# A change to a kernel

A Trainium2 kernel in raw Bass. Each change is traced through the code before it is run; then its result is given, and at the end why.

## The inputs

From the reference program:

~~~python
D_MODEL = 1024
BATCH = 1
SEQ = 1024
DEPTH = 1
CTX_LEN = 256
GRID_W = 64
D_F = D_MODEL // 2
N_FG = 4
FG = D_F // N_FG
D_M = D_MODEL // 2
N_H = 4
DH = D_M // N_H
CHUNK = 64
CONV_K = 3
N_GATE_KINDS = 4
FORGET_BIAS_LO = 3.0
FORGET_BIAS_HI = 6.0
N_BRANCH = 2
N_EXPERTS = 16
CAP_FACTOR = 2
D_FF_E = D_MODEL
EPS = 1e-6
OFF_F = 0
OFF_QK = OFF_F + D_F
OFF_V = OFF_QK + 2 * D_M
OFF_O = OFF_V + D_M
OFF_G = OFF_O + D_M
OFF_BR = OFF_G + N_GATE_KINDS * N_H
IN_COLS = OFF_BR + N_BRANCH * D_MODEL
D_G = D_MODEL // 4
N_GROUPS = 5
D_MIX = N_GROUPS * D_G
N_SUB = 4
HEAD_DIM = D_G // N_SUB
CONV_A = 3
CONV_D = 31
CHUNK_2 = 128
POOL_WINDOWS = (2, 4, 8, 16)
MEM_LEN = 256
LN_EPS = 1e-5
DEEPNORM_ALPHA = (2.0 * DEPTH) ** 0.25
DEEPNORM_BETA = (8.0 * DEPTH) ** -0.25
SPLIT_SIZES = (D_G, D_G, D_G, D_G, D_G, D_G, D_G, D_G, D_G, D_MIX)
D_IN = sum(SPLIT_SIZES)
SPLIT_OFFSETS = tuple(int(o) for o in np.cumsum(SPLIT_SIZES)[:-1])
_drawn_inputs = setup_inputs
def setup_inputs(seed=0):
    out = dict(first_inputs(seed))
    for name, value in second_inputs(seed + 1).items():
        if name != "x":
            out[name + "_2"] = value
    return out
def setup_inputs(seed=0):
    import zlib
    import numpy as np
    out = dict(_drawn_inputs(seed))
    spreads = {}
    factors = {'ctx': 7.316,
     'c_ctx': 6.714,
     'b_ada': 3.637,
     'g_norm1': 8.0,
     'g_norm2': 8.0,
     'g_final': 2.789,
     'mem_2': 4.315,
     'sg_ln_g_2': 29.144,
     'sg_ln_b_2': 29.714,
     'sg_b_2': 19.687,
     'pool_scale_2': 15.641,
     'cc_dw_b_2': 28.062,
     'cc_ln_g_2': 54.871,
     'cc_ln_b_2': 51.183,
     'w_kv_2': 3.981}
    for name, (base, spread) in spreads.items():
        noise = np.random.default_rng([zlib.crc32(name.encode()), seed]).standard_normal(out[name].shape)
        drawn = base * np.exp(spread * noise) if base else spread * noise
        out[name] = __import__('jax').numpy.asarray(drawn.astype(out[name].dtype))
    for name, factor in factors.items():
        out[name] = (out[name] * factor).astype(out[name].dtype)
    return out
~~~

## The kernel

This version passes the check below. Parts that the changes do not touch are left out, as marked.

~~~python
import math
import numpy as np
import concourse.bass as bass
from concourse import mybir
F32 = mybir.dt.float32
F32R = mybir.dt.float32r
U32 = mybir.dt.uint32
ALU = mybir.AluOpType
ACT = mybir.ActivationFunctionType
X = mybir.AxisListType.X
P = 128
D = 1024
KD = D // P
T = 1024
TT = T // P
# ... lines 16 to 30 left out
NE = 16
# ... lines 32 to 41 left out
QT_ = T // 4 + 1
# ... lines 43 to 51 left out
KINDS = {
# ... lines 53 to 59 left out
KIND_OF = {f"{what}_{kind}": kind for kind, names in KINDS.items() for what in names.split()}
KIND_OF |= {name: "evacuated" for name in "xm_ac xm_ctx gate_parts gate_rows v_rows xt_ac ot u aa_ac a5 pos qos memt k2 v2 lt vg yd yc apT xn_evac dg xa ba u2 xc q2".split()}
KIND_OF |= {name: "squares" for name in "squares squares2 squares3 csquares".split()}
KIND_OF |= {name: "scan_ac" for name in "dec e end".split()}
KIND_OF |= {name: "attention_ac" for name in "aexp csilu gsilu gh".split()}
KIND_OF |= {name: "step" for name in "ada_sum conv_sum cell_zero den norm1_rs norm2_rs norm3_rs af_max af_sum af_rs top_step g_stats g_aggr g_rs conv_a amax_raw arecip pool_step crs ln_step t2 mixb at x2t xr_ve".split()}
# ... lines 66 to 72 stand in the diff
class Signals:
    def __init__(self, nc):
# ... lines 75 to 83 left out
    def up(self, name, *event, by=1):
        kind = KIND_OF.get(name, name)
        value = self.now[kind] = self.now.get(kind, 0) + by
        if self.counting:
            self.values[(name, *event)] = self.values[name] = value
        return self.sem(name), by
    def landed(self, name, *event):
        return self.up(name, *event, by=16)
    def at(self, name, *event):
        if self.counting:
            return self.sem(name), 1
        return self.sem(name), self.values[(name, *event) if event else name]
class Banks:
    def __init__(self, at):
        self.at, self.of = at, {}
# ... lines 99 to 101 left out
    def take(self, fill, until, bank=None):
        if bank is None:
            bank = self.k % 8
            self.k += 1
        free, self.until[bank], self.of[fill] = self.until[bank], until, bank
        return bank, self.at(*free)
class Tensors:
    pass
def place(nc):
    t = Tensors()
    made = {}
    def sb(name, shape, dt=F32, at=None):
        nonlocal free
        size = 4 * math.prod(shape[1:])
        if at is None:
            at = free
        free = (at + size + 31) // 32 * 32
        made[name] = at
        return nc.alloc_sbuf_tensor_at(name, shape, dt, offset=at)
    free = (nc.sbuf_base + 31) // 32 * 32
    t.ident = sb("ident", [P, P])
    t.ones = sb("ones", [P, P])
# ... lines 124 to 133 left out
    t.ga1b = sb("ga1b", [P, D])
    t.ga2b = sb("ga2b", [P, D])
    t.mod1 = sb("mod1", [P, 4, KD])
    t.mod2 = sb("mod2", [P, 2, KD])
    t.small = sb("small", [P, 64])
    t.group_sum = sb("group_sum", [P, NE])
# ... lines 140 to 143 left out
    t.wslot = [sb(f"wslot{s}", [P, KD * 512]) for s in range(3)]
    slots = made["wslot0"]
    t.half = [t.wslot[n // 2][:, (n % 2) * 2048:(n % 2) * 2048 + 2048] for n in range(6)]
# ... lines 147 to 161 left out
    t.silu_pad = sb("silu_padded", [P, KD, 32])
# ... lines 163 to 169 stand in the diff
    t.cacc2 = sb("conv_acc_ctx", [P, NCTX])
# ... lines 171 to 178 left out
    t.dec_end = [sb(f"dec_end{d}", [P, NH, 1]) for d in range(2)]
# ... lines 180 to 185 stand in the diff
    xh = made["XT_hi"]
# ... lines 187 to 191 left out
    t.FTH = sb("FT_hi", [P, NH, T], F32R, at=slots + 2 * 16384)
# ... lines 193 to 199 stand in the diff
    behind_mg = free
    t.s1 = [sb(f"gate_f{n}", [P, 512]) for n in range(2)]
    t.tmp = [sb(f"attn_tmp{n}", [P, 512], at=None if n else behind_mg) for n in range(2)]
    t.wr = sb("w_router", [P, KD, 32])
# ... lines 204 to 207 left out
    t.af = sb("affinity", [P, 4, 64], at=made["params1"])
# ... lines 209 to 211 left out
    t.MH = sb("merged_hi", [P, KD, T], F32R, at=xh)
    t.ML = [sb(f"merged_lo{n}", [P, 4, T], F32R, at=a) for n, a in enumerate((mix, mg_b))]
    t.WH = [sb(f"w_out_hi{n}", [P, KD, 512], F32R, at=a) for n, a in enumerate((slots + 2 * 16384, mix + 16384))]
    t.WL = [sb(f"w_out_lo{n}", [P, KD, 512], F32R, at=slots + 16384 * n) for n in range(2)]
# ... lines 216 to 219 left out
    t.xm = sb("expert_x_mod", [P, KD, P])
    t.xh = sb("expert_xT_hi", [P, KD, P], F32R)
    t.xlo = sb("expert_xT_lo", [P, KD, P], F32R)
# ... lines 223 to 254 left out
    t.ln_mv = sb("ln_mv", [P, TT, 2])
    t.ln_sd = sb("ln_sd", [P, TT, 1])
    t.W1R = sb("w_out2_raw", [P, NMIX, 512], F32, at=w1)
    return t
def build(nc, A, C, out, scratch):
    t = place(nc)
    signals = Signals(nc)
    up, landed, at = signals.up, signals.landed, signals.at
    psum = [nc.alloc_psum_tensor(f"bank{b}", [P, BANK], F32) for b in range(8)]
    banks = Banks(at)
    take, bank_of = banks.take, banks.of
    rows_of = lambda ap: ap.rearrange("a (r p) -> (a r) p", p=P)
    row_of = lambda ap: ap.partition_broadcast(P).rearrange("p a n -> p (a n)")
    by_k = lambda ap: ap.rearrange("o (k p) n -> p (o k) n", p=P)
    w_ada, w_in, w_out, w_in2, w_out2 = (by_k(A[n]) for n in ("w_ada", "w_in", "w_out", "w_in_2", "w_out_2"))
    x_rows, ctx_rows = A["x"][0], A["ctx"][0]
    tile_of = lambda v, j: v[j * P:(j + 1) * P, :]
    xn_rows, x2_rows, xf_rows, ld_rows = (scratch[n] for n in ("xn", "x2", "xf", "ld"))
    out_rows = out.rearrange("b t n -> (b t) n")
    expert_w = A["experts"]
    as_cols = lambda s: s[:, :].rearrange("p (k n) -> p k n", k=KD)
    as_rows4 = lambda s: s.rearrange("p (k n) -> p k n", k=4)
    cols256 = lambda s: s.rearrange("p (k n) -> p k n", k=KD)
    halves = lambda n: slice(n * 512, (n + 1) * 512)
    blocks = lambda j: slice(j * P, (j + 1) * P)
# ... lines 280 to 299 left out
    MG = lambda k, cols: (MG_a if k < 4 else t.MG_b)[:, k % 4, cols]
    ML = lambda k, cols: t.ML[k // 4][:, k % 4, cols]
# ... lines 302 to 309 left out
    xn, junk2 = [t.FT[:, n, :] for n in range(3)], t.FT[:, 3, :]
# ... lines 311 to 315 left out
    af = t.af[:, :, :].rearrange("p j (h e) -> p j h e", h=2)[:, :, :, 0:NE]
    by_half = lambda v: v.rearrange("p (j h) a -> p j h a", h=2)
    LT = t.memory[:, :, :, :].rearrange("p a b n -> p (a b n)")
# ... lines 319 to 324 stand in the diff
    b2_raw = [t.half[0], t.half[1], t.half[4][:, 0:1024]]
    b2_at = lambda n: 2 if n == N_COLS + 2 else n % 2
    def b2_source(n):
        if n < N_COLS:
            return w_in2[:, :, 256 * B2_COLS[n]:256 * B2_COLS[n] + 256]
        k0, k1 = B2_ROWS[n - N_COLS]
# ... lines 331 to 351 left out
    XR = [t.XR_[:, j, :] for j in range(TT - 1)] + [t.memory[:, :, :, :].rearrange("p a b n -> p (a b n)")]
    lnr = [t.ga1b, t.ga2b]
# ... lines 354 to 363 left out
    def sync_program(sp):
# ... lines 365 to 386 left out
        for n, c in enumerate((OFF_QK, OFF_QK + 512, OFF_V)):
            sp.wait_ge(*at("ada_filled", n))
            sp.dma_start(as_cols(t.wslot[n]), w_in[:, :, c:c + 512]).then_inc(*landed(f"wslot{n}", "qk" if n < 2 else "v"))
        sp.wait_ge(*at("rows_turned", 2, KD - 1))
        sp.dma_start(RS, C["reset"]).then_inc(*landed("reset"))
        sp.dma_start(t.ga1b[:, :], row_of(A["b_ada"][:, 2 * D:3 * D])).then_inc(*landed("b_ada_rows", 0))
        sp.dma_start(t.ga2b[:, :], row_of(A["b_ada"][:, 5 * D:6 * D])).then_inc(*landed("b_ada_rows", 1))
# ... lines 394 to 407 left out
        for n in range(4):
            if n > 1:
                sp.wait_ge(*at("ada_half", n - 2))
            part, k0 = n // 2, 4 * (n % 2)
            sp.dma_start(ada_in_h[n % 2], w_ada[:, k0:k0 + 4, halves(4 + part)]).then_inc(*landed(f"ada_ring{n % 2}", n))
        sp.wait_ge(*at("ld_stored"))
        for d in range(2):
            sp.wait_ge(*at("qk_filled", 4 * d + 3, 768))
# ... lines 416 to 422 stand in the diff
        sp.wait_ge(*at("v_filled", NC - 1))
        sp.dma_start(as_cols(t.wslot[2]), w_in[:, :, OFF_O:OFF_O + 512]).then_inc(*landed("wslot2", "o"))
# ... lines 425 to 430 left out
        sp.dma_start(t.alt[:, :], C["alternating"]).then_inc(*landed("dft", 1))
        for n in range(12):
            if n > 1:
                sp.wait_ge(*at("ada_part", n - 2))
            sp.dma_start(ada_ring[n % 2], w_ada[:, :, 3 * D + 256 * n:3 * D + 256 * n + 256]).then_inc(*landed(f"ada_ring{n % 2}", 4 + n))
# ... lines 436 to 439 left out
        def branch_weights(name, tile):
            sp.dma_start(br_raw[name], A[f"branch_{name}"][tile, :, :].rearrange("p (k n) -> p k n", k=KD)).then_inc(*landed(f"half{BR[name]}", name, tile))
# ... lines 442 to 445 left out
        for tile in range(7):
            for m, name in enumerate("fm"):
                sp.wait_ge(*at("bg_filled", 2 * tile + 1, m))
# ... lines 449 to 457 stand in the diff
        for j in range(TT):
            sp.wait_ge(*at("x2", 1, j))
            sp.dma_start(tile_of(x2_rows, j), X2[:, j, :]).then_inc(*landed("x2_stored", j))
            if j > 0:
                sp.wait_ge(*at("xn", j - 1))
                sp.dma_start(tile_of(xn_rows, j - 1), xn[(j - 1) % 3]).then_inc(*landed(f"xn_stored{(j - 1) % 3}", j - 1))
        sp.wait_ge(*at("xn", TT - 1))
        sp.dma_start(tile_of(xn_rows, TT - 1), xn[(TT - 1) % 3]).then_inc(*landed(f"xn_stored{(TT - 1) % 3}", TT - 1))
        sp.wait_ge(*at("out_filled", 1, TT - 1))
        for n in range(N_UNITS):
            if n >= SLOTS:
                sp.wait_ge(*at("e_lo", n - SLOTS))
            sp.dma_start(t.half[n % SLOTS], expert_w[n // UNITS, n % UNITS, :, :]).then_inc(*landed(f"raw{n % SLOTS}", n))
# ... lines 471 to 473 left out
        sp.wait_ge(*at("scattered", NE - 1))
        for j in range(TT):
            sp.dma_start(XF[:, j, :], tile_of(x2_rows, j)).then_inc(*landed(f"rows{j}", "final"))
        for j in range(TT):
            sp.wait_ge(*at("xf", j))
            sp.dma_start(tile_of(xf_rows, j), XF[:, j, :]).then_inc(*landed("xf_stored", j))
        for n in range(2, N_COLS + 2):
            sp.wait_ge(*at("b2_filled", n - 2, 1, 1))
            sp.dma_start(b2_view(b2_raw, n), b2_source(n)).then_inc(*landed(f"b2_raw{n % 2}", n))
# ... lines 483 to 491 stand in the diff
            src, n = ((t.silu_rows, 16), (t.params1, 64), (t.params2, 72), (t.params3, 76))[i]
# ... lines 493 to 596 left out
                mm = pe.matmul(o, kw[d][:, h, :], t.V[:, c, h, :], start=True, stop=True)
            mm.then_inc(*up("added", s, d))
# ... lines 599 to 611 stand in the diff
        for bank in (0, 1, 4, 5):
            pe.wait_ge(*at(*banks.until[bank]))
# ... lines 614 to 661 left out
        for gi in range(NH):
# ... lines 663 to 666 left out
            for half in range(2):
                b, free = take(("u", gi, half), ("u", gi, half))
                pe.wait_ge(*free)
# ... lines 670 to 675 stand in the diff
        for j in range(16):
            mm = pe.matmul(psum[b][:, j:j + 1], ada_acc(j // 2)[:, blocks(j % 2)], t.ones[:, 0:1], start=True, stop=True)
# ... lines 678 to 696 left out
        b, free = take(("a5",), ("a5",))
# ... lines 698 to 718 left out
        for n in range(16):
            tile, half = n // 2, n % 2
            for m, name in enumerate("fm"):
# ... lines 722 to 725 left out
                product3(psum[b][:, :], br_hi[name], br_lo[name], 0, halves(half)).then_inc(*up("bg_filled", n, m))
            if half == 0:
                pe.wait_ge(*at("w_lo", "y", tile))
            for m, parts in enumerate((ft_parts, ot_parts)):
                b, free = take(("by", n, m), ("t1", n) if m == 0 else ("t2", n))
                pe.wait_ge(*free)
                for k in range(4):
# ... lines 733 to 735 left out
                    xh, xl = parts(k, halves(half))
                    pe.matmul(psum[b][:, :], wh, xh, start=k == 0, stop=False)
                    pe.matmul(psum[b][:, :], wh, xl, start=False, stop=False)
                    mm = pe.matmul(psum[b][:, :], wl, xh, start=False, stop=k == 3)
                mm.then_inc(*up("by_filled", n, m))
# ... lines 741 to 747 stand in the diff
                mm.then_inc(*up("xn_turned", j, half))
        def logits_part(half):
# ... lines 750 to 757 stand in the diff
                    k = 2 * g + n
                    mm = pe.matmul(psum[b][32 * g:32 * g + 32, :], t.wr[:, k, :], MG(k, halves(half)), start=n == 0, stop=n == 1, tile_position=(0, 32 * g))
            mm.then_inc(*up("lt_filled", half))
        for half in range(2):
            group = 1 if half else 4
            for j0 in range(0, TT, group):
# ... lines 764 to 768 left out
                for k in range(KD):
                    if j0 == 0:
                        pe.wait_ge(*at("wo_lo", half, k))
                        if half == 0:
                            pe.wait_ge(*at("ml", k))
                    for jj, bank in enumerate(taken):
                        js = blocks(j0 + jj)
                        pe.matmul(bank[:, :], t.MH[:, k, js], t.WH[half][:, k, :], start=k == 0, stop=False)
                        pe.matmul(bank[:, :], t.MH[:, k, js], t.WL[half][:, k, :], start=False, stop=False)
                        mm = pe.matmul(bank[:, :], ML(k, js), t.WH[half][:, k, :], start=False, stop=k == KD - 1)
# ... lines 779 to 781 left out
                    turn_rows(j0 - 2)
# ... lines 783 to 794 stand in the diff
        pe.wait_ge(*free)
        for j in range(4):
            mm = pe.transpose(psum[b][0:64, blocks(j)], t.af[:, j, :], t.ident[:, :])
# ... lines 798 to 814 left out
        b, free = take(("top",), ("top",))
        pe.wait_ge(*free)
        pe.wait_ge(*at("top_list"))
# ... lines 818 to 826 left out
        for event in banks.until:
            pe.wait_ge(*at(*event))
# ... lines 829 to 835 stand in the diff
        def turn_hidden(e, half):
# ... lines 837 to 842 left out
        def expert_product(n, bank, x_hi, x_lo):
# ... lines 844 to 846 left out
            for k in range(4):
                kk = 4 * part + k
                pe.matmul(bank[:, :], x_hi[:, kk, :], t.e_hi[r][:, k, :], start=kk == 0, stop=False)
                pe.matmul(bank[:, :], x_hi[:, kk, :], t.e_lo[r][:, k, :], start=False, stop=False)
                mm = pe.matmul(bank[:, :], x_lo[:, kk, :], t.e_hi[r][:, k, :], start=False, stop=kk == KD - 1)
# ... lines 852 to 860 stand in the diff
                    expert_product(n, psum[u // 2], t.xh, t.xlo)
                    if u == 5:
                        turn_hidden(e, 0)
                    if u == 7 and e + 1 < NE:
# ... lines 865 to 933 left out
        b, free = take(("sgw",), ("wt",))
# ... lines 935 to 1042 left out
    def scalar_program(ac):
        filled = lambda *fill: psum[bank_of[fill]]
# ... lines 1045 to 1096 left out
        for c, n in SPANS:
            ac.wait_ge(*at("gates_filled", c))
            ac.activation(G[:, c:c + n], filled("gates", c)[0:16, 0:n], ACT.Identity, bias=t.bgates[:, 0:1]).then_inc(*up("gate_rows", c))
        ac.wait_ge(*at("gates_ve", "abs"))
        ac.activation(WA, WA, ACT.Exp, scale=-1.0).then_inc(*up("gates_ac", "exp"))
        ac.wait_ge(*at("gates_ac", "exp"))
        ac.activation(WA, WA, ACT.Ln, bias=1.0).then_inc(*up("gates_ac", "ln"))
# ... lines 1104 to 1106 left out
        ac.activation(M, M, ACT.Exp, scale=-1.0, bias=t.lnscale[:, 0:1]).then_inc(*up("gates_ac", "m"))
# ... lines 1108 to 1121 left out
        def value_rows(j):
            ac.wait_ge(*at("v_filled", j))
            ac.copy(t.V[:, j, :, 0:DH], filled("v", j)[:, :].rearrange("p (h n) -> p h n", h=NH)).then_inc(*up("v_rows", j))
        for j in range(NC - 4):
            value_rows(j)
        ac.wait_ge(*at("qk_silu", 7))
# ... lines 1128 to 1134 stand in the diff
                ac.wait_ge(*at("ld_x"))
            if s == 1:
# ... lines 1137 to 1160 left out
        def split_pair(hi, raw, name, event):
            ac.wait_ge(*at(f"half{raw}", name, event) if name in "fm" else at(f"half{raw}", name))
            ac.copy(cols256(t.half_r[hi]), cols256(t.half[raw])).then_inc(*up("w_hi", name, event))
# ... lines 1164 to 1187 left out
        for i in range(0, 8, 2):
            pair, nt = i // 4, i % 4
            ac.wait_ge(*at("aa_filled", i))
            ac.copy(AA[:, nt, 2 * pair:2 * pair + 2, :], filled("aa", i)[:, :].rearrange("p (g n) -> p g n", g=2)).then_inc(*up("aa_ac", i))
        ac.wait_ge(*at("a5_filled"))
        ac.copy(t.A5[:, :], filled("a5")[0:1, :]).then_inc(*up("a5"))
        ac.wait_ge(*at("folded", 3))
        for gi in range(NH):
# ... lines 1196 to 1198 left out
            ac.copy(pos[gi % 2], filled("po", gi)[:, 0:QT_]).then_inc(*up("pos", gi))
            ac.wait_ge(*at("qo_filled", gi))
            ac.copy(qos[gi % 2], filled("qo", gi)[:, 0:QT_]).then_inc(*up("qos", gi))
            if gi == 0:
                ac.wait_ge(*at("mod2_filled"))
            if gi < 2:
                ac.copy(t.OTH[:, gi, :], t.OT[:, gi, :]).then_inc(*up("ot_hi", gi))
            else:
                ac.copy(ot_gap(gi, 0, T), t.OT[:, gi, :].rearrange("p (a n) -> p a n", a=4)).then_inc(*up("ot_hi", gi))
        ac.wait_ge(*at("qe_filled", 3))
        for gi in range(NH):
            ac.wait_ge(*at("ft", gi))
            ac.copy(t.FTH[:, gi, :], t.FT[:, gi, :]).then_inc(*up("ft_hi", gi))
        for n in range(16):
            for m, (name, dst) in enumerate((("f", t.s1[n % 2][:, :]), ("m", s2[n % 2]))):
                if n > 1:
                    ac.wait_ge(*at("merged", n - 2))
                ac.wait_ge(*at("bg_filled", n, m))
                ac.activation(dst, filled("bg", n, m)[:, :], ACT.Sigmoid).then_inc(*up("bg", n, m))
                if n % 2 and n < 15:
# ... lines 1219 to 1228 stand in the diff
            if j:
                ac.wait_ge(*at("squares2", j - 1))
            ac.activation(junk2, X2[:, j, :], ACT.Square, accum_out=t.small[:, j:j + 1]).then_inc(*up("squares2", j))
# ... lines 1232 to 1246 stand in the diff
        for j in range(TT):
            if j > 0:
                norm2(j - 1)
            if j > 1:
# ... lines 1251 to 1262 stand in the diff
        ac.dma_start(w_kv, by_k(A["w_kv_2"])).then_inc(*landed("w_kv"))
        ac.wait_ge(*at("af_sub"))
        ac.activation(af, af, ACT.Exp).then_inc(*up("af_exp"))
        def split_unit(n):
            r = n % SLOTS
            ac.wait_ge(*at(f"raw{r}", n))
            if n >= SLOTS:
                ac.wait_ge(*at("e_used", n - SLOTS))
            ac.copy(t.e_hi[r][:, :, :], e_raw[r]).then_inc(*up("e_hi", n))
# ... lines 1272 to 1275 left out
        for k2 in range(4):
            ac.wait_ge(*at("mem_turned", k2))
            ac.copy(memT[:, 2 * k2:2 * k2 + 2, :], filled("memt", k2)[:, :].rearrange("p (k n) -> p k n", k=2)).then_inc(*up("memt", k2))
        for tile in range(2):
            ac.wait_ge(*at("k2_filled", tile))
            ac.copy(t.K2T[:, tile, :], filled("k2", tile)[:, 0:MEM]).then_inc(*up("k2", tile))
        for m in range(2):
            ac.wait_ge(*at("v2_filled", m))
            ac.copy(t.V2[:, m, :], filled("v2", m)[:, 0:DG]).then_inc(*up("v2", m))
# ... lines 1285 to 1298 stand in the diff
                ac.wait_ge(*at("e_used", UNITS * e - 1))
            turned = psum[6 + half][:, :].rearrange("p (k n) -> p k n", k=4)
            ac.copy(t.hid_hi[:, 4 * half:4 * half + 4, :], turned).then_inc(*up("hid_hi", e, half))
        ac.wait_ge(*at("logits"))
        for n in range(3):
            ac.wait_ge(*at(f"xn_stored{n}"))
        ac.wait_ge(*at("top", "tokens"))
        split_x(0)
        for e in range(NE):
            for u in range(UNITS):
                if UNITS * e + u + AHEAD < N_UNITS:
                    split_unit(UNITS * e + u + AHEAD)
                if u in (1, 5):
                    half = u // 4
                    ac.wait_ge(*at("e_used", UNITS * e + u))
# ... lines 1314 to 1468 left out
    def vector_program(ve):
        filled = lambda *fill: psum[bank_of[fill]]
        def settle(ins, name, *event):
            ins.then_inc(*up(name, *event))
            ve.wait_ge(*at(name, *event))
# ... lines 1474 to 1504 left out
        for u in range(4):
# ... lines 1506 to 1514 left out
            scale = t.mod1[:, 0::2, ks]
# ... lines 1516 to 1553 left out
        def ada_half(n, ring, slot, acc, first_part):
            part, k0 = n // 2, 4 * (n % 2)
# ... lines 1556 to 1565 left out
        for tile in range(8):
# ... lines 1567 to 1592 left out
            if tile == 4:
                ve.wait_ge(*at("packed_turned"))
# ... lines 1595 to 1608 stand in the diff
            outputs = s >= 2
            for d in range(2):
# ... lines 1611 to 1660 left out
        for j in range(TT):
# ... lines 1662 to 1664 left out
            ve.wait_ge(*at("xh", j))
            js = slice(NCTX + j * P, NCTX + j * P + P)
            ve.tensor_tensor(t.XL_all[:, :, js], t.XT[:, :, js], t.XH[:, :, blocks(j)].bitcast(F32), ALU.subtract).then_inc(*up("xl", j))
# ... lines 1668 to 1671 left out
        def fold(gi):
# ... lines 1673 to 1675 left out
            ve.tensor_tensor(UO[:, gi, 1:512], t.uT[:, gi, 1:512], t.uT[:, gi, T - 1:512:-1], ALU.subtract).then_inc(*up("folded", gi))
        for n in range(5, 12):
            ada_part(n)
# ... lines 1679 to 1684 stand in the diff
        ve.scalar_tensor_tensor(t.mod2[:, 0, :], t.mod2[:, 0, :], 1.0, t.col1[:, 8:16], ALU.add, ALU.mult).then_inc(*up("mod2", "scale"))
        for n in range(2):
            ve.wait_ge(*at("ga2_filled", n))
            ve.tensor_tensor(t.ga2b[:, halves(n)], filled("ga2", n)[:, :], t.ga2b[:, halves(n)], ALU.add).then_inc(*up("ga2", n))
        def split_branch(name, tile):
            ve.wait_ge(*at("w_hi", name, tile))
            ve.tensor_tensor(br_lo[name], br_raw[name], br_hi[name].bitcast(F32), ALU.subtract).then_inc(*up("w_lo", name, tile))
# ... lines 1692 to 1697 left out
        def split_scan_out(h):
# ... lines 1699 to 1701 left out
            ve.tensor_tensor(by4(t.OTL), by4(t.OT), hi.bitcast(F32), ALU.subtract).then_inc(*up("ot_lo", h))
        ve.wait_ge(*at("aa_ve"))
        ve.wait_ge(*at("a5_filled"))
        for gi in range(NH):
# ... lines 1706 to 1711 left out
            ve.tensor_tensor(diff_p, even, pos[gi % 2], ALU.subtract).then_inc(*up("diff_p", gi))
# ... lines 1713 to 1721 left out
            ve.tensor_tensor(t.FT[:, gi, 2 * q + 1:3 * q], diff_p[:, 1:q], diff_q[:, 1:q], ALU.subtract).then_inc(*up("ft", gi))
# ... lines 1723 to 1725 left out
        for gi in range(NH):
# ... lines 1727 to 1733 stand in the diff
            ve.wait_ge(*at("bg", n, 1))
            ve.wait_ge(*at("by_filled", n, 0))
# ... lines 1736 to 1752 stand in the diff
            ve.wait_ge(*at("norm2_sd", j))
            settle(ve.reciprocal(t.small[:, 48 + j:49 + j], t.small[:, 32 + j:33 + j]), "norm2_rs", j)
            if j > 2:
# ... lines 1756 to 1766 stand in the diff
                    split_w_out(1, j)
                ve.wait_ge(*at("out_filled", half, j))
                ve.wait_ge(*at(f"rows{j}", "again"))
                settle(ve.tensor_tensor(t.tmp[j % 2][:, :], filled("out", half, j)[:, :], t.ga1b[:, halves(half)], ALU.mult), "x2t", half, j)
                o = X2[:, j, halves(half)]
                ve.tensor_tensor(o, o, t.tmp[j % 2][:, :], ALU.add).then_inc(*up("x2", half, j))
# ... lines 1773 to 1778 stand in the diff
        settle(ve.tensor_reduce(top.rearrange("p j h a -> p j (h a)"), lg, X, ALU.max), "af_max")
        ve.tensor_tensor(af, lg, top.to_broadcast([P, 4, 2, NE]), ALU.subtract).then_inc(*up("af_sub"))
        ve.wait_ge(*at("af_exp"))
        settle(ve.tensor_reduce(total.rearrange("p j h a -> p j (h a)"), af, X, ALU.add), "af_sum")
        settle(ve.reciprocal(total, total), "af_rs")
        ve.tensor_tensor(af, af, total.to_broadcast([P, 4, 2, NE]), ALU.mult).then_inc(*up("af"))
        ve.wait_ge(*at("af_turned"))
        settle(ve.tensor_copy(AT, filled("at")[0:64, :]), "at")
# ... lines 1787 to 1795 left out
        ve.tensor_scalar(t.idx_r[:, :], t.idx[:, ::-1], 512.0, None, ALU.add).then_inc(*up("top_list"))
# ... lines 1797 to 1802 left out
        ve.tensor_tensor(t.weight_of[:, :], first(0), other, ALU.max).then_inc(*up("top", "weights"))
        settle(ve.tensor_tensor(stays, first(0), other, ALU.is_ge), "top_step", CAP, 1)
        settle(ve.tensor_tensor(apart, first(1), t.pick[:, 3, :], ALU.subtract), "top_step", CAP, 2)
        settle(ve.tensor_tensor(apart, apart, stays, ALU.mult), "top_step", CAP, 3)
        ve.tensor_tensor(t.token_of[:, :], apart, t.pick[:, 3, :], ALU.add).then_inc(*up("top", "tokens"))
        def split_unit(n):
            r = n % SLOTS
# ... lines 1810 to 1817 stand in the diff
            ks = slice(4 * half, 4 * half + 4)
            ve.tensor_tensor(t.hid_lo[:, ks, :], turned, t.hid_hi[:, ks, :].bitcast(F32), ALU.subtract).then_inc(*up("hid_lo", e, half))
# ... lines 1820 to 1822 left out
        for e in range(NE):
            for u in range(UNITS):
                if UNITS * e + u + AHEAD < N_UNITS:
                    split_unit(UNITS * e + u + AHEAD)
                if u in (3, 7):
                    half = u // 4
                    ve.wait_ge(*at("e_used", UNITS * e + u))
# ... lines 1830 to 1832 left out
                    ve.tensor_tensor(t.hid[:, halves(half)], psum[u // 2][:, :], t.silu[:, half, :], ALU.mult).then_inc(*up("hid", e, half))
# ... lines 1834 to 1839 left out
                if u in (10, 11):
                    half = u - 10
                    ve.wait_ge(*at("e_used", UNITS * e + u))
# ... lines 1843 to 2006 left out
        for c in range(2 * len(GATED)):
# ... lines 2008 to 2019 left out
            ve.tensor_tensor(GL(tile, hs), tm[m], t.GH[:, tile, hs].bitcast(F32), ALU.subtract).then_inc(*up("gl", c))
# ... lines 2021 to 2030 left out
        for half in range(2):
            hs = halves(half)
            for j in range(TT):
# ... lines 2034 to 2037 left out
                if half == 0:
                    if j < 5:
                        ks = slice(2 * j, 2 * j + 2)
                        ve.wait_ge(*at("w1_hi", j))
                        ve.tensor_tensor(t.W1L[:, ks, :], t.W1R[:, ks, :], t.W1H[:, ks, :].bitcast(F32), ALU.subtract).then_inc(*up("w1_lo", j))
                    continue
# ... lines 2044 to 2056 stand in the diff
        po.memset(t.ones[:, :], 1.0).then_inc(*up("ones"))
        po.wait_ge(*at("rows_turned", 2, KD - 1))
# ... lines 2059 to 2066 left out
        po.wait_ge(*at("ada_half", 3))
        po.wait_ge(*at("packed"))
        po.memset(t.H[:, :, :], 0.0).then_inc(*up("h_zero"))
        po.wait_ge(*at("mask"))
# ... lines 2071 to 2077 stand in the diff
                if s > 2:
                    po.wait_ge(*at("num", s - 1, d, 1))
# ... lines 2080 to 2086 left out
        po.wait_ge(*at("top", "tokens"))
# ... lines 2088 to 2111 left out
            po.tensor_tensor(XR[j], XR[j], lnr[1][:, :], ALU.add).then_inc(*up("ln_po", j))
# ... lines 2113 to 2122 left out
INPUTS = [
# ... lines 2124 to 2128 left out
def constants():
# ... lines 2130 to 2152 left out
    group_sum = np.zeros((P, NE), np.float32)
    group_sum[np.arange(P), np.arange(P) % 32 % NE] = np.where(np.arange(P) % 32 < NE, 1.0, 0.0)
    return {
        "group_sum": group_sum,
# ... lines 2157 to 2163 stand in the diff
    by_k = lambda w: w[0].reshape(NE, KD, P, D)
    cut = lambda w, part, half: by_k(w)[:, 4 * part:4 * part + 4, :, 512 * half:512 * half + 512].transpose(0, 2, 1, 3).reshape(NE, P, 2048)
    units = [cut(w, part, half) for half in range(2) for w in (w_gate, w_up) for part in range(2)]
    units += [cut(w_down, part, half) for part in range(2) for half in range(2)]
    return np.ascontiguousarray(np.stack(units, 1))
# ... lines 2169 to 2173 left out
def kernel(**inputs):
# ... lines 2175 to 2183 left out
    aps = {k: nc.dram_tensor(k, a.shape, mybir.dt.from_np(a.dtype), kind="ExternalInput").ap() for k, a in arrays.items()}
    A = {k: aps[f"in_{k}"] for k in (*INPUTS, "w_gates", "branch_f", "branch_m", "branch_y", "experts")}
# ... lines 2186 to 2192 left out
~~~

## The check

Each version is built for the chip and then run in the instruction-level simulator with its race detector on. The run must end, and the outputs must be finite and agree with the reference within bounds. A version can fail by a data race, a semaphore race, a deadlock, NaN or inf, wrong values, a read of memory that it has not written, or a refusal by the build. The simulator fills memory that was never written with NaN and refuses most reads of bytes that still belong to an earlier tile.

## Change 1, to the kernel above

~~~diff
--- before.py
+++ after.py
@@ -66,7 +66,7 @@
 KIND_OF |= {name: "modulation" for name in "rows_scaled xt_ve xm_ve columns ada_rows mod1 ada_half ada_part ga1 ga2 mod2".split()}
 KIND_OF |= {name: "scan_ve" for name in "kw p h cell h_gated".split()}
 KIND_OF |= {name: "fourier_ve" for name in "folded aa_ve diff_p diff_q ft".split()}
-KIND_OF |= {name: "router_ve" for name in "af_sub af top_list top".split()}
+KIND_OF |= {name: "router_ve" for name in "lt_ve xn_ve af_sub af top_list top".split()}
 KIND_OF |= {name: "attention_ve" for name in "amax ap aout ccent cvar_evac cnorm gm gl".split()}
 KIND_OF |= {name: "gating_ve" for name in "sgw wt vn_ve ca ya yb".split()}
 KIND_OF |= {name: "zeroed" for name in "silu_pad_zero wg_pad gates_zeroed pads_zeroed h_zero ones ones_col b2_zeros".split()}
@@ -163,7 +163,6 @@
     free = behind_v
     t.COL = sb("COL", [P, NC, 32])
     behind_lstm = free
-    t.acc_ga1 = sb("ada_acc_ga1", [P, D])
     t.grid = [sb(f"grid{i}", [P, (ROWS + 2) * (GRID_W + 2)]) for i in range(2)]
     t.gctx = [sb(f"gctx{i}", [P, NCTX + 2]) for i in range(2)]
     t.cacc = sb("conv_acc", [P, T])
@@ -180,6 +179,7 @@
     t.em = [sb(f"em{d}", [P, NH, P]) for d in range(2)]
     t.qd = [sb(f"qd{d}", [P, NH, P]) for d in range(2)]
     t.den = [sb(f"den{d}", [P, NH, 1]) for d in range(2)]
+    t.acc_ga1 = sb("ada_acc_ga1", [P, D])
     t.OT = sb("OT", [P, NH, T], at=behind_h)
     t.FT = sb("FT", [P, NH, T])
     t.XH = sb("XT_hi", [P, KD, T], F32R)
@@ -193,7 +193,7 @@
     t.OTH = sb("OT_hi", [P, 2, T], F32R, at=slots + 16384)
     t.uT = sb("uT", [P, NH, T], at=behind_xh)
     t.cs = sb("dft_channels", [P, 2 * P])
-    t.alt = sb("alternating", [1, 512])
+    t.alt = sb("alternating", [1, QT_])
     t.A5 = sb("along_channels_512", [1, NH * P])
     t.MG_b = sb("merged_b", [P, 4, T], at=behind_xh)
     mg_b = behind_xh
@@ -319,6 +319,7 @@
     e_raw = [as_rows4(t.half[r]) for r in range(6)]
     UNITS, SLOTS, AHEAD = 12, 6, 4
     N_UNITS = NE * UNITS
+    x_pieces = lambda e: ((0, 4), (4, KD)) if e == 0 else ((0, KD),)
     B2_COLS = (8, 7, 6, 0, 1, 2, 3, 4, 5, 13, 9, 10, 11, 12)
     B2_ROWS = ((0, 4), (4, 8), (8, 10))
     N_COLS = len(B2_COLS)
@@ -416,7 +417,6 @@
             sp.dma_start(ld_x[d], ld_rows[4 * d:4 * d + 4, NCTX:TA].partition_broadcast(P)).then_inc(*landed("ld_x", d))
         sp.wait_ge(*at("conv", 7))
         sp.wait_ge(*at("qk_silu", 7))
-        sp.wait_ge(*at("ga1_filled", 1))
         for d in range(2):
             sp.dma_start(t.ld_ctx[d][:, :, :], ld_rows[4 * d:4 * d + 4, 0:NCTX].partition_broadcast(P)).then_inc(*landed("ld_ctx", d))
         sp.dma_start(t.maskt[:, :, :], C["mask"]).then_inc(*landed("mask"))
@@ -449,9 +449,11 @@
                 branch_weights(name, tile + 1)
             sp.wait_ge(*at("by_filled", 2 * tile + 1, 1))
             branch_weights("y", tile + 1)
-        for half, event in enumerate((("bg_filled", 15, 1), ("by_filled", 15, 1))):
-            sp.wait_ge(*at(*event))
-            sp.dma_start(as_cols(t.wslot[half]), w_out[:, :, halves(half)]).then_inc(*landed(f"wslot{half}", "out"))
+        for n in range(2):
+            sp.wait_ge(*at("bg_filled", 15, n))
+            sp.dma_start(as_rows4(t.half[n]), w_out[:, 4 * n:4 * n + 4, halves(0)]).then_inc(*landed(f"half{n}", "out"))
+        sp.wait_ge(*at("by_filled", 15, 1))
+        sp.dma_start(as_cols(t.wslot[1]), w_out[:, :, halves(1)]).then_inc(*landed("wslot1", "out"))
         sp.wait_ge(*at("merged", 15))
         for j in range(TT):
             sp.dma_start(X2[:, j, :], tile_of(x_rows, j)).then_inc(*landed(f"rows{j}", "again"))
@@ -483,9 +485,12 @@
         sp.wait_ge(*at("gl"))
         sp.dma_start(b2_view(b2_raw, N_COLS + 2), b2_source(N_COLS + 2)).then_inc(*landed("b2_raw2", N_COLS + 2))
         sp.dma_start(t.W1R[:, :, :], w_out2[:, :, 512:1024]).then_inc(*landed("w_out2_half"))
-        for j in range(TT):
-            sp.wait_ge(*(at("ln_ve") if j == TT - 1 else at("ln_po", j)))
+        for j in range(TT - 1):
+            sp.wait_ge(*at("ln_po", j))
             sp.dma_start(tile_of(out_rows, j), XR[j]).then_inc(*landed("out_stored", j))
+        for half in range(2):
+            sp.wait_ge(*at("ln_ve", half))
+            sp.dma_start(tile_of(out_rows, TT - 1)[:, halves(half)], XR[TT - 1][:, halves(half)]).then_inc(*landed("out_stored", TT - 1, half))
         sp.wait_ge(*at("out_stored"))
     def tensor_program(pe):
         def turn_params(i):
@@ -599,13 +604,6 @@
         pe.wait_ge(*at("wslot2", "v"))
         for j in range(NC - 4):
             value_rows(j)
-            if j == 2:
-                pe.wait_ge(*at("ada_half", 3))
-                pe.wait_ge(*at("ones"))
-                for n in range(2):
-                    b, free = take(("ga1", n), ("ga1", n))
-                    pe.wait_ge(*free)
-                    pe.matmul(psum[b][:, :], t.ones[:, :], t.acc_ga1[:, halves(n)], start=True, stop=True).then_inc(*up("ga1_filled", n))
         pe.wait_ge(*at("ones_col"))
         pe.wait_ge(*at("v_rows", 1))
         pe.wait_ge(*at("qk_silu", 7))
@@ -670,6 +668,12 @@
                 if gi == 0:
                     pe.wait_ge(*at("xl", 4 * half + 3))
                 product3(psum[b][:, :], cols256(t.half_r[2 + n]), cols256(t.half_r[n]), (gi % 2) * P, halves(half)).then_inc(*up("u_filled", gi, half))
+        pe.wait_ge(*at("ada_half", 3))
+        pe.wait_ge(*at("ones"))
+        for n in range(2):
+            b, free = take(("ga1", n), ("ga1", n))
+            pe.wait_ge(*free)
+            pe.matmul(psum[b][:, :], t.ones[:, :], t.acc_ga1[:, halves(n)], start=True, stop=True).then_inc(*up("ga1_filled", n))
         b, free = take(("mod2",), ("mod2", "cols"))
         pe.wait_ge(*free)
         pe.wait_ge(*at("ada_part", 7))
@@ -741,7 +745,7 @@
         def turn_rows(j):
             pe.wait_ge(*at("xn", j))
             for half in range(2):
-                b, free = take(("xn", j, half), ("xn_evac", j, half))
+                b, free = take(("xn", j, half), ("xn_evac", j, half) if (j, half) != (TT - 1, 1) else ("xn_ve",))
                 pe.wait_ge(*free)
                 for k in range(4):
                     mm = pe.transpose(psum[b][:, blocks(k)], xn[j % 3][:, blocks(4 * half + k)], t.ident[:, :])
@@ -750,8 +754,10 @@
             if half == 0:
                 pe.wait_ge(*at("w_router"))
                 pe.wait_ge(*at("wr_pad"))
-            pe.wait_ge(*at("xn_evac", 4 * half + 3, 1))
-            b, free = take(("lt", half), ("lt", half))
+            pe.wait_ge(*at("xn_evac", 4 * half + 3, 1 - half))
+            if half:
+                pe.wait_ge(*at("xn_ve"))
+            b, free = take(("lt", half), ("lt",) if half else ("lt_ve",))
             pe.wait_ge(*free)
             for n in range(2):
                 for g in range(4):
@@ -783,12 +789,13 @@
         turn_rows(TT - 2)
         logits_part(0)
         turn_rows(TT - 1)
-        logits_part(1)
-        b, free = take(("logits",), ("af_sub",))
+        logits_bank, free = take(("logits",), ("af_sub",))
         pe.wait_ge(*free)
         for j in range(TT):
-            pe.wait_ge(*at("lt", j // 4))
-            mm = pe.matmul(psum[b][:, j * NE:(j + 1) * NE], LT[:, blocks(j)], t.group_sum[:, :], start=True, stop=True)
+            if j == 4:
+                logits_part(1)
+            pe.wait_ge(*at("lt" if j > 3 else "lt_ve"))
+            mm = pe.matmul(psum[logits_bank][:, j * NE:(j + 1) * NE], LT[:, blocks(j)], t.group_sum[:, :], start=True, stop=True)
         mm.then_inc(*up("logits"))
         pe.wait_ge(*at("af"))
         b, free = take(("at",), ("at",))
@@ -829,7 +836,7 @@
         def turn_x(e):
             pe.wait_ge(*at("gathered", e))
             if e:
-                pe.wait_ge(*at("x_mod", e - 1))
+                pe.wait_ge(*at("x_mod", e - 1, KD))
             for kk in range(KD):
                 mm = pe.transpose(psum[4 + kk // 4][:, blocks(kk % 4)], t.xs[:, blocks(kk)], t.ident[:, :])
             mm.then_inc(*up("x_turned", e))
@@ -852,9 +859,10 @@
             mm.then_inc(*up("e_used", n))
         turn_x(0)
         for e in range(NE):
-            pe.wait_ge(*at("x_lo", e))
             for u in range(UNITS):
                 n = UNITS * e + u
+                if u < len(x_pieces(e)):
+                    pe.wait_ge(*at("x_lo", e, x_pieces(e)[u][1]))
                 if u < 8:
                     if u % 4 == 2 and e:
                         pe.wait_ge(*at("y", e - 1, u // 4))
@@ -1128,7 +1136,6 @@
         ac.wait_ge(*at("ld_ctx"))
         ac.wait_ge(*at("col"))
         ac.wait_ge(*at("conv", 7))
-        ac.wait_ge(*at("ga1_filled", 1))
         for s in range(STEPS):
             outputs = s >= 2
             if s == 2:
@@ -1219,10 +1226,11 @@
                     split_branch(name, n // 2 + 1)
             if n % 2 and n < 15:
                 split_branch("y", n // 2 + 1)
-        ac.wait_ge(*at("merged", 15))
-        ac.dma_start(t.wr[:, :, 0:NE], by_k(A["w_router"])).then_inc(*landed("w_router"))
+        def split_merged(k):
+            ac.wait_ge(*at("merged", 2 * k + 1))
+            ac.copy(t.MH[:, k, :], MG(k, slice(0, T))).then_inc(*up("mh", k))
         def split_w_out(half, k):
-            ac.wait_ge(*at(f"wslot{half}", "out"))
+            ac.wait_ge(*at("wslot1" if half else f"half{k // 4}", "out"))
             ac.copy(t.WH[half][:, k, :], as_cols(t.wslot[half])[:, k, :]).then_inc(*up("wo_hi", half, k))
         def norm2(j):
             ac.wait_ge(*at("x2", 1, j))
@@ -1232,15 +1240,21 @@
             ac.wait_ge(*at("norm2_ms", j))
             ac.activation(t.small[:, 32 + j:33 + j], t.small[:, 16 + j:17 + j], ACT.Sqrt).then_inc(*up("norm2_sd", j))
         def turn_rows(j):
-            for half in range(2):
+            for half in range(1 if j == TT - 1 else 2):
                 ac.wait_ge(*at("xn_turned", j, half))
                 for k in range(4):
                     kk = 4 * half + k
                     ins = ac.activation(MG(kk, blocks(j)), filled("xn", j, half)[:, blocks(k)], ACT.Identity, scale=t.mod2[:, 0, kk:kk + 1], bias=t.mod2[:, 1, kk:kk + 1])
                 ins.then_inc(*up("xn_evac", j, half))
-        for k in range(KD):
+        split_merged(0)
+        split_merged(1)
+        ac.wait_ge(*at("by_filled", 15, 0))
+        split_w_out(0, 0)
+        split_w_out(0, 1)
+        for k in range(2, KD):
+            split_merged(k)
             split_w_out(0, k)
-            ac.copy(t.MH[:, k, :], MG(k, slice(0, T))).then_inc(*up("mh", k))
+        ac.dma_start(t.wr[:, :, 0:NE], by_k(A["w_router"])).then_inc(*landed("w_router"))
         for j in range(TT):
             split_w_out(1, j)
         ac.wait_ge(*at("mod2", "scale"))
@@ -1251,12 +1265,9 @@
                 turn_rows(j - 2)
         norm2(TT - 1)
         turn_rows(TT - 2)
-        def evacuate_logits(half):
-            ac.wait_ge(*at("lt_filled", half))
-            ac.copy(LT[:, halves(half)], filled("lt", half)[:, :]).then_inc(*up("lt", half))
         turn_rows(TT - 1)
-        evacuate_logits(0)
-        evacuate_logits(1)
+        ac.wait_ge(*at("lt_filled", 1))
+        ac.copy(LT[:, halves(1)], filled("lt", 1)[:, :]).then_inc(*up("lt"))
         ac.wait_ge(*at("x2_stored"))
         ac.wait_ge(*at("xn", TT - 1))
         ac.dma_start(mem_rows, A["mem_2"].rearrange("b (m p) n -> p (b m) n", p=P)).then_inc(*landed("mem"))
@@ -1285,14 +1296,15 @@
         def split_x(e):
             ac.wait_ge(*at("x_turned", e))
             if e:
-                ac.wait_ge(*at("x_lo", e - 1))
-            for kk in range(KD):
-                ins = ac.activation(t.xm[:, kk, :], psum[4 + kk // 4][:, blocks(kk % 4)], ACT.Identity, scale=t.mod2[:, 0, kk:kk + 1], bias=t.mod2[:, 1, kk:kk + 1])
-            ins.then_inc(*up("x_mod", e))
-            ac.wait_ge(*at("x_mod", e))
-            if e:
-                ac.wait_ge(*at("e_used", UNITS * (e - 1) + 7))
-            ac.copy(t.xh[:, :, :], t.xm[:, :, :]).then_inc(*up("x_hi", e))
+                ac.wait_ge(*at("x_lo", e - 1, KD))
+            for k0, k1 in x_pieces(e):
+                for kk in range(k0, k1):
+                    ins = ac.activation(t.xm[:, kk, :], psum[4 + kk // 4][:, blocks(kk % 4)], ACT.Identity, scale=t.mod2[:, 0, kk:kk + 1], bias=t.mod2[:, 1, kk:kk + 1])
+                ins.then_inc(*up("x_mod", e, k1))
+                ac.wait_ge(*at("x_mod", e, k1))
+                if e:
+                    ac.wait_ge(*at("e_used", UNITS * (e - 1) + 7))
+                ac.copy(t.xh[:, k0:k1, :], t.xm[:, k0:k1, :]).then_inc(*up("x_hi", e, k1))
         def split_hidden(e, half):
             ac.wait_ge(*at("hid_turned", e, half))
             if e:
@@ -1595,14 +1607,8 @@
                 ve.tensor_copy(t.COL[:, :, :], filled("col")[:, 0:32 * NC].rearrange("p (c r) -> p c r", r=32)).then_inc(*up("col"))
             if tile >= 4:
                 ada_half(tile - 4, ada_in_h, tile % 2, t.acc_ga1, 0)
-            if tile == 7:
-                ve.wait_ge(*at("b_ada_rows"))
-                for n in range(2):
-                    ve.wait_ge(*at("ga1_filled", n))
-                    ve.tensor_tensor(t.ga1b[:, halves(n)], filled("ga1", n)[:, :], t.ga1b[:, halves(n)], ALU.add).then_inc(*up("ga1", n))
         ve.wait_ge(*at("qk_silu", 7))
         ve.wait_ge(*at("conv", 7))
-        ve.wait_ge(*at("ga1_filled", 1))
         settle(ve.memset(t.CS[:, :, :, :], 0.0), "cell_zero")
         ve.wait_ge(*at("h_zero"))
         for s in range(STEPS):
@@ -1679,6 +1685,10 @@
         ve.memset(UO[:, :, 0:1], 0.0)
         for gi in range(NH):
             fold(gi)
+        ve.wait_ge(*at("b_ada_rows"))
+        for n in range(2):
+            ve.wait_ge(*at("ga1_filled", n))
+            ve.tensor_tensor(t.ga1b[:, halves(n)], filled("ga1", n)[:, :], t.ga1b[:, halves(n)], ALU.add).then_inc(*up("ga1", n))
         ve.wait_ge(*at("mod2_filled"))
         ve.tensor_tensor(t.mod2[:, 1, :], filled("mod2")[:, 0:8], t.col1[:, 40:48], ALU.add)
         settle(ve.tensor_tensor(t.mod2[:, 0, :], filled("mod2")[:, 8:16], t.col1[:, 48:56], ALU.add), "mod2", "cols")
@@ -1727,7 +1737,17 @@
             ve.wait_ge(*at("ft_hi", gi))
             ve.tensor_tensor(t.FTL[:, gi, :], t.FT[:, gi, :], t.FTH[:, gi, :].bitcast(F32), ALU.subtract).then_inc(*up("ft_lo", gi))
         split_scan_out(3)
+        def split_merged(k):
+            ve.wait_ge(*at("mh", k))
+            every = slice(0, T)
+            ve.tensor_tensor(ML(k, every), MG(k, every), t.MH[:, k, :].bitcast(F32), ALU.subtract).then_inc(*up("ml", k))
+        def split_w_out(half, k):
+            ve.wait_ge(*at("wo_hi", half, k))
+            ve.tensor_tensor(t.WL[half][:, k, :], as_cols(t.wslot[half])[:, k, :], t.WH[half][:, k, :].bitcast(F32), ALU.subtract).then_inc(*up("wo_lo", half, k))
         for n in range(16):
+            if n == 15:
+                split_merged(0)
+                split_merged(1)
             a, b = t.s1[n % 2][:, :], s2[n % 2]
             if n % 2 and n < 15:
                 split_branch("f", n // 2 + 1)
@@ -1736,17 +1756,19 @@
             ve.tensor_tensor(a, filled("by", n, 0)[:, :], a, ALU.mult).then_inc(*up("t1", n))
             if n % 2 and n < 15:
                 split_branch("m", n // 2 + 1)
+            if n == 15:
+                split_w_out(0, 0)
+                split_w_out(0, 1)
             ve.wait_ge(*at("by_filled", n, 1))
             settle(ve.tensor_tensor(b, filled("by", n, 1)[:, :], b, ALU.mult), "t2", n)
             ve.tensor_tensor(MG(n // 2, halves(n % 2)), a, b, ALU.add).then_inc(*up("merged", n))
             if n % 2 and n < 15:
                 split_branch("y", n // 2 + 1)
-        ve.wait_ge(*at("merged", 15))
+        for k in range(2, KD):
+            split_merged(k)
+            split_w_out(0, k)
         ve.memset(t.wr[:, :, NE:32], 0.0).then_inc(*up("wr_pad"))
         ve.memset(t.af[:, :, :], 0.0)
-        def split_w_out(half, k):
-            ve.wait_ge(*at("wo_hi", half, k))
-            ve.tensor_tensor(t.WL[half][:, k, :], as_cols(t.wslot[half])[:, k, :], t.WH[half][:, k, :].bitcast(F32), ALU.subtract).then_inc(*up("wo_lo", half, k))
         def norm2(j):
             ve.wait_ge(*at("squares2", j))
             ve.tensor_scalar(t.small[:, 16 + j:17 + j], t.small[:, j:j + 1], 1.0 / D, EPS, ALU.mult, ALU.add).then_inc(*up("norm2_ms", j))
@@ -1756,11 +1778,6 @@
                 ve.wait_ge(*at(f"xn_stored{j % 3}", j - 3))
                 ve.wait_ge(*at("xn_turned", j - 3, 1))
             ve.tensor_scalar(xn[j % 3], X2[:, j, :], t.small[:, 48 + j:49 + j], None, ALU.mult).then_inc(*up("xn", j))
-        for k in range(KD):
-            split_w_out(0, k)
-            ve.wait_ge(*at("mh", k))
-            every = slice(0, T)
-            ve.tensor_tensor(ML(k, every), MG(k, every), t.MH[:, k, :].bitcast(F32), ALU.subtract).then_inc(*up("ml", k))
         for half in range(2):
             for j in range(TT):
                 if half == 0:
@@ -1773,6 +1790,13 @@
                 if half and j > 0:
                     norm2(j - 1)
         norm2(TT - 1)
+        ve.wait_ge(*at("lt_filled", 0))
+        ve.tensor_copy(LT[:, halves(0)], filled("lt", 0)[:, :]).then_inc(*up("lt_ve"))
+        ve.wait_ge(*at("mod2", "scale"))
+        ve.wait_ge(*at("xn_turned", TT - 1, 1))
+        for k in range(4):
+            ins = ve.tensor_scalar(MG(4 + k, blocks(TT - 1)), filled("xn", TT - 1, 1)[:, blocks(k)], t.mod2[:, 0, 4 + k:5 + k], t.mod2[:, 1, 4 + k:5 + k], ALU.mult, ALU.add)
+        ins.then_inc(*up("xn_ve"))
         ve.wait_ge(*at("logits"))
         lg = filled("logits")[:, 0:TT * NE].rearrange("p (h j e) -> p j h e", h=2, e=NE)
         top, total = (by_half(t.red[:, n, :, :]) for n in range(2))
@@ -1810,8 +1834,9 @@
             ve.wait_ge(*at("e_hi", n))
             ve.tensor_tensor(t.e_lo[r][:, :, :], e_raw[r], t.e_hi[r][:, :, :].bitcast(F32), ALU.subtract).then_inc(*up("e_lo", n))
         def split_x(e):
-            ve.wait_ge(*at("x_hi", e))
-            ve.tensor_tensor(t.xlo[:, :, :], t.xm[:, :, :], t.xh[:, :, :].bitcast(F32), ALU.subtract).then_inc(*up("x_lo", e))
+            for k0, k1 in x_pieces(e):
+                ve.wait_ge(*at("x_hi", e, k1))
+                ve.tensor_tensor(t.xlo[:, k0:k1, :], t.xm[:, k0:k1, :], t.xh[:, k0:k1, :].bitcast(F32), ALU.subtract).then_inc(*up("x_lo", e, k1))
         def split_hidden(e, half):
             ve.wait_ge(*at("hid_hi", e, half))
             turned = psum[6 + half][:, :].rearrange("p (k n) -> p k n", k=4)
@@ -2044,13 +2069,19 @@
                 settle(ins, "ln_step", j, 0)
                 settle(ve.bn_aggr(t.ln_mv[:, j, :], t.ln_stats[:, j, :, :].rearrange("p a b -> p (a b)")), "ln_step", j, 1)
                 ve.tensor_scalar(t.ln_sd[:, j, :], t.ln_mv[:, j, 1:2], LN_EPS, None, ALU.add).then_inc(*up("ln_ms", j))
+                if j == TT - 1:
+                    ve.wait_ge(*at("ln_rows"))
+                    settle(ve.scalar_tensor_tensor(XR[j], XR[j], t.ln_mv[:, j, 0:1], lnr[0][:, :], ALU.subtract, ALU.mult), "ln_mul", j)
                 ve.wait_ge(*at("ln_sd", j))
                 settle(ve.reciprocal(t.ln_sd[:, j, :], t.ln_sd[:, j, :]), "ln_step", j, 2)
+                if j == TT - 1:
+                    break
                 settle(ve.tensor_scalar(XR[j], XR[j], t.ln_mv[:, j, 0:1], t.ln_sd[:, j, :], ALU.subtract, ALU.mult), "ln_step", j, 3)
                 ve.wait_ge(*at("ln_rows"))
                 ve.tensor_tensor(XR[j], XR[j], lnr[0][:, :], ALU.mult).then_inc(*up("ln_mul", j))
-        ve.wait_ge(*at("ln_mul", TT - 1))
-        ve.tensor_tensor(XR[TT - 1], XR[TT - 1], lnr[1][:, :], ALU.add).then_inc(*up("ln_ve"))
+        for half in range(2):
+            o = XR[TT - 1][:, halves(half)]
+            ve.scalar_tensor_tensor(o, o, t.ln_sd[:, TT - 1, :], lnr[1][:, halves(half)], ALU.mult, ALU.add).then_inc(*up("ln_ve", half))
     def pool_program(po):
         po.memset(t.silu_pad[:, :, :], 0.0).then_inc(*up("silu_pad_zero"))
         po.memset(t.wg[:, :, 16:32], 0.0).then_inc(*up("wg_pad"))
@@ -2071,7 +2102,6 @@
         po.wait_ge(*at("ld_x"))
         po.wait_ge(*at("conv", 7))
         po.wait_ge(*at("qk_silu", 7))
-        po.wait_ge(*at("ga1_filled", 1))
         for s in range(2, STEPS):
             for d in range(2):
                 cx = chunk_at(s, d) - 2
@@ -2157,7 +2187,7 @@
         "ident": np.eye(P, dtype=np.float32), "mask": tri, "sel": sel, "reset": reset,
         "dft_channels": channels.astype(np.float32), "dft_cos": np.cos(angt).astype(np.float32),
         "dft_sin": np.sin(angt).astype(np.float32),
-        "alternating": np.where(n % 2 == 0, 1.0, -1.0).astype(np.float32)[None, :],
+        "alternating": np.where(n % 2 == 0, 1.0, -1.0).astype(np.float32)[None, :QT_],
         "tril": np.tril(np.ones((P, P), np.float32)), "pool_fix": fix, "pool_inv": inv,
     }
 def expert_units(w_gate, w_up, w_down):
~~~

### Trace

1. Hunks in order.
- `KIND_OF`: `lt_ve` and `xn_ve` join `router_ve`.
- Placement: `acc_ga1` (4096 B) leaves `behind_lstm` and follows `den`; `alt` goes from 512 to `QT_` = 257 columns.
- `x_pieces`: two pieces for expert 0, one otherwise.
- sync: the `ga1_filled` wait goes; `w_out` half 0 comes as `half0`, `half1`; the last output row goes out in two halves.
- tensor: the `ga1` matmuls move behind the `u` products; the last `xn` bank is freed by `xn_ve`; the logits order changes; `x_mod` and `x_lo` waits name pieces.
- vector: `ga1` adds move, `ml`/`wo_lo` start inside n = 15, new `lt_ve`, `xn_ve`, and the LN tail.
- pool: one wait goes. Constants: `alternating` is cut.

2. `router_ve`: are all increments from one engine, in order? `lt_ve` gives 1, `xn_ve` 2, then `af_sub`, `af`, `top_list`, `top`, all in `vector_program`. Every `at` takes its value from the same table, so the shift of two is carried along.

3. `acc_ga1`. Vector writes it at tiles 4 to 7; PE now reads it after the last `u` product. Could scan buffers hit it? `em`, `qd` and `den` are allocated just before it and take 4096 + 4096 + 64 B, so they are disjoint from it. That is why sync's `ga1_filled` wait can go: it guarded the old place, which scan buffers reached. Could `OT`, `XT_hi`, `uT` or `alt` reach it? `OT` starts at `behind_h`, whose value is left out; the 32 KiB of `OT` and `FT` are followed by 32 KiB of `XT_hi`, then `uT` (16 KiB), `cs` (1024 B) and `alt`. The sum cannot be formed from printed lines. `alt` shrinks from 2048 to 1056 B after rounding, moving `A5` down. This place stays as a residual risk.

4. Do the removed waits also guard something else? Pool keeps `ada_half` 3, `conv` 7, `qk_silu` 7. Vector issued `ada_half` itself. Scalar keeps `conv` 7, `col` and `ld_ctx`; sync keeps `conv` 7 and `qk_silu` 7. The location of `ada_in_h` is left out, so nothing printed shows a loss.

5. `ga1` matmuls: PE waits `ada_half` 3 and `ones`, takes banks with their free events, and increments `ga1_filled`. Vector waits `b_ada_rows` and each fill before writing `ga1b`. Cycle? Vector's folds need only the `u` evacuations, which precede on PE; the `ga1` bank events are older than the matmuls. `ga1b` is first multiplied in the `out` loop, later on vector. No cycle.

6. `alt` and its constant both have 257 columns, so the DMA shapes agree. The reading matmul is left out; its partners `pos` and `qos` use `0:QT_`.

7. `w_out` half 0. `half0` is bytes 0 to 8191 of `wslot0`, columns k = 0..3; `half1` is k = 4..7. `as_rows4` with k = 4 gives [P, 4, 512], matching `w_out[:, 4n:4n+4, 0:512]`. The scalar wait uses `half{k // 4}`. The old load of all `wslot0` needed `bg_filled` 15,1 only, so it held just the f and m weights. Does `half0` belong to f? `BR` is left out; the waits pair n = 0 with f and n = 1 with m.

8. `WH[0]` is at `slots + 32768`, the bytes of `FT_hi`. `by` with m = 0 reads `ft_parts`; scalar waits `by_filled` 15,0 before `split_w_out(0, 0)`, closing it. `WL[0]` lies on `wslot0` and is subtracted in place after `wo_hi`. `wslot1` holds `OT_hi` and is loaded after `by_filled` 15,1.

9. `MH` is at `XT_hi`, read by the `bg` products. Scalar reaches `split_merged(0)` after `bg_filled` 15,1, so those reads are over. k = 0 waits `merged` 1, k = 7 waits `merged` 15. `ML[1]` is on `MG_b`, in place after `mh`. `ML[0]` is at `mix`, whose alias with `MG_a` is left out; if something read by `by` 15 lay there, the early write at n = 15 would race. The `mg_b` pairing in the same `enumerate` points to an in-place pair.

10. Deadlock at n = 15? Vector waits `mh` 0 and 1, which need `bg_filled` 15 and `merged` 1, 3. After `t1` it waits `wo_hi` 0,0, which needs `by_filled` 15,0 and the `half0` load. PE's `by` 15,1 does not depend on vector's n = 15 results: four takes per n put its previous user at n = 13. It proceeds.

11. Router weights: `wr` starts at `behind_mg + 2048`, over `gate_f1`, used at n = 15. Scalar's DMA follows `split_merged(7)`, hence `merged` 15. Vector's pad memset follows `mh` 7, which implies the same.

12. Logits. `lt_ve` follows `lt_filled` 0 and copies columns 0..511; PE matmuls j = 0..3 wait it. `logits_part(1)` waits `xn_evac` 7,0 and `xn_ve`. Vector's `xn_ve` waits `xn_turned` 7,1 and `mod2`, and writes k = 4..7, block 7; scalar writes k = 0..3 from another bank. `out_filled` 1,7 has ended the ML reads. `logits_bank` is retained across the inner take; each column range is its own start/stop matmul and no accumulation is interrupted. The two-pointer-scalar operands are both fp32, and only one tensor input is in PSUM.

13. Experts: for e = 0, `x_lo` 4 gates u = 0 and `x_lo` 8 gates u = 1. Units alternate part 0, 1, so kk 0..3 then 4..7. Later pieces write disjoint slices; `turn_x(e)` waits `x_mod` e−1, 8. Keys with `KD` exist for every e.

14. LN tail, j = 7: (x − mean)·g is settled, the reciprocal is settled, then x·rstd + b per half. The order is algebraically equal. `ln_rows` is waited before g and b are read. The `break` leaves the half = 1 inner loop at its last trip. Sync waits each `ln_ve`; `out_stored` reaches 9·16 = 144 and the final wait takes the last value.

15. Weighing. The synchronisation that is printed closes everywhere. The riskiest access is PE's late read of `acc_ga1`, ordered by `ada_half` 3 but dependent on hidden offsets; next is `ML[0]` written during n = 15, ordered behind `mh`. The expectation is a pass; should it fail, an overlap there would show first as a race or a stale read.

Verdict before the run: it passes the check (chance of passing: 80 in 100).

### Result

The version passed the check. It also gave the right result on a Trainium2 chip.

## Why change 1 passed

A near version failed with a semaphore race:

~~~text
SemaphoreRace: Activation (I-9454) waits for semaphore $120 wslot0 >= 32, which can be met by SP (I-14577) (incremented it to 32) and also by SP (I-14579) (incremented it to 48): on hardware the wait may pass after either.
~~~

From that version to this one:

~~~diff
--- before.py
+++ after.py
@@ -450,7 +450,9 @@
             sp.wait_ge(*at("by_filled", 2 * tile + 1, 1))
             branch_weights("y", tile + 1)
-        for half, k0, k1, event in ((0, 0, 4, ("bg_filled", 15, 0)), (0, 4, KD, ("bg_filled", 15, 1)), (1, 0, KD, ("by_filled", 15, 1))):
-            sp.wait_ge(*at(*event))
-            sp.dma_start(as_cols(t.wslot[half])[:, k0:k1, :], w_out[:, k0:k1, halves(half)]).then_inc(*landed(f"wslot{half}", "out", k0))
+        for n in range(2):
+            sp.wait_ge(*at("bg_filled", 15, n))
+            sp.dma_start(as_rows4(t.half[n]), w_out[:, 4 * n:4 * n + 4, halves(0)]).then_inc(*landed(f"half{n}", "out"))
+        sp.wait_ge(*at("by_filled", 15, 1))
+        sp.dma_start(as_cols(t.wslot[1]), w_out[:, :, halves(1)]).then_inc(*landed("wslot1", "out"))
         sp.wait_ge(*at("merged", 15))
         for j in range(TT):
@@ -788,13 +790,11 @@
         logits_part(0)
         turn_rows(TT - 1)
-        b, free = take(("logits",), ("af_sub",))
+        logits_bank, free = take(("logits",), ("af_sub",))
         pe.wait_ge(*free)
-        logits_bank = b
         for j in range(TT):
             if j == 4:
                 logits_part(1)
             pe.wait_ge(*at("lt" if j > 3 else "lt_ve"))
-            b = logits_bank
-            mm = pe.matmul(psum[b][:, j * NE:(j + 1) * NE], LT[:, blocks(j)], t.group_sum[:, :], start=True, stop=True)
+            mm = pe.matmul(psum[logits_bank][:, j * NE:(j + 1) * NE], LT[:, blocks(j)], t.group_sum[:, :], start=True, stop=True)
         mm.then_inc(*up("logits"))
         pe.wait_ge(*at("af"))
@@ -1231,5 +1231,5 @@
             ac.copy(t.MH[:, k, :], MG(k, slice(0, T))).then_inc(*up("mh", k))
         def split_w_out(half, k):
-            ac.wait_ge(*at(f"wslot{half}", "out", 0 if half else k // 4 * 4))
+            ac.wait_ge(*at("wslot1" if half else f"half{k // 4}", "out"))
             ac.copy(t.WH[half][:, k, :], as_cols(t.wslot[half])[:, k, :]).then_inc(*up("wo_hi", half, k))
         def norm2(j):
~~~

The easiest place to break was the split load of `w_out` half 0. The SP queue issues two DMAs into the two halves of `wslot0`, with only a `bg_filled` wait before each and no wait for the first to land.

In the near version both ended in `landed(f"wslot{half}", "out", k0)` with half 0, so both raised `wslot0`. The message shows the increments to 32 and to 48, and the Activation wait for 32, which either DMA could meet. Its match in the code is `at(f"wslot{half}", "out", 0 ...)` in `split_w_out`. The Trainium skill's DMA page gives the ground: up to 16 engines finish independently, so a later DMA's early completions can fill an earlier DMA's count.

This version writes the same bytes but uses `landed(f"half{n}", "out")`, and waits on `half{k // 4}`: k = 0..3 on `half0`, k = 4..7 on `half1`. Each counter then has one `w_out` load. Earlier branch loads on these counters have likely been consumed before `bg_filled` 15; `BR` and some PE waits are left out. `wslot1` receives one whole load. The rule comes from the message and the skill page; the run shows the race only in the simulator, and no chip run of the near version is shown.

The trace in hindsight. Step 11 is false about the place of `wr`. `attn_tmp0` is put back at `behind_mg` and `attn_tmp1` follows it at `behind_mg + 2048`, so `wr` starts at `behind_mg + 4096`, behind `gate_f1`; it is `attn_tmp1` that lies over `gate_f1`. The waits that step 11 names for the router load and the pad memset do stand in the code. Steps 7 and 8 came nearest to the fault of the near version: they set out the bytes of `half0` and `half1` and cited the `half{k // 4}` wait, but never asked whether two loads in flight share a counter. That is the risk the near version met, so "The synchronisation that is printed closes everywhere" in step 15 claims more than was tested. These numbers hold: 8192 B per half, 1056 B for `alt`, the previous bank user at n = 13, 9·16 = 144. Steps 3, 4, 7 and 9 lean on left-out offsets, `ada_in_h`, `BR` and `MG_a`; step 5's first use of `ga1b` also rests on unprinted lines. The pass settles the doubts about `acc_ga1` and `ML[0]` for this version.

To carry over. When one DMA is split into pieces whose consumers wait for each piece separately, check that pieces in flight together raise different semaphores, since a shared count does not tell which piece landed, even from one issuing queue.
